# A change to a kernel

A Trainium2 kernel in Tile. Each change is traced through the code before it is run; then its result is given, and at the end why.

## The inputs

From the reference program:

~~~python
D_MODEL = 1024
BATCH = 1
SEQ = 256
DEPTH = 1
PLE_DIM = 256
ATTN_HEADS = 8
HEAD_DIM = 64
ATTN_WIDTH = ATTN_HEADS * HEAD_DIM
MOBA_BLOCK = 256
MOBA_TOPK = 3
Q_CHUNK = 128
REL_BUCKETS = 32
REL_MAX_DIST = 128
SSM_WIDTH = 512
SSM_GROUP = 16
SSM_GROUPS = SSM_WIDTH // SSM_GROUP
SSM_STATE = 64
DT_MIN = 1e-3
DT_MAX = 1e-1
IN_SIZES = (ATTN_WIDTH, ATTN_WIDTH, ATTN_WIDTH, ATTN_WIDTH,
            SSM_WIDTH, SSM_WIDTH,
            D_MODEL, D_MODEL)
IN_WIDTH = sum(IN_SIZES)
IN_SPLITS = tuple(int(s) for s in np.cumsum(IN_SIZES)[:-1])
DEEPNORM_ALPHA = (2.0 * DEPTH) ** 0.25
DEEPNORM_BETA = (8.0 * DEPTH) ** -0.25
LN_EPS = 1e-5
kernel_name = "moba_s5_gated_hybrid_deepnorm"
_drawn_inputs = setup_inputs
def setup_inputs(seed: int = 0) -> dict:
    key = jax.random.key(seed)
    ks = jax.random.split(key, 20)
    f32 = jnp.float32
    def nrm(k, shape, scale):
        return scale * jax.random.normal(k, shape, f32)
    n = jnp.arange(SSM_STATE, dtype=f32)
    return {
        'x': nrm(ks[0], (BATCH, SEQ, D_MODEL), 1.0),
        'p': nrm(ks[1], (DEPTH, BATCH, SEQ, PLE_DIM), 1.0),
        'w_in': nrm(ks[2], (DEPTH, D_MODEL, IN_WIDTH), D_MODEL ** -0.5),
        'w_attn_proj': nrm(ks[3], (DEPTH, ATTN_WIDTH, D_MODEL), ATTN_WIDTH ** -0.5),
        'w_ssm_proj': nrm(ks[4], (DEPTH, SSM_WIDTH, D_MODEL), SSM_WIDTH ** -0.5),
        'w_out': nrm(ks[5], (DEPTH, D_MODEL, D_MODEL), DEEPNORM_BETA * D_MODEL ** -0.5),
        'ssm_a_re': -0.5 * jnp.exp(nrm(ks[6], (DEPTH, SSM_GROUPS, SSM_STATE), 0.05)),
        'ssm_a_im': math.pi * n + nrm(ks[7], (DEPTH, SSM_GROUPS, SSM_STATE), 0.01),
        'ssm_log_dt': jax.random.uniform(ks[8], (DEPTH, SSM_GROUPS), f32,
                                         math.log(DT_MIN), math.log(DT_MAX)),
        'ssm_b_re': nrm(ks[9], (DEPTH, SSM_GROUPS, SSM_STATE, SSM_GROUP), (2 * SSM_GROUP) ** -0.5),
        'ssm_b_im': nrm(ks[10], (DEPTH, SSM_GROUPS, SSM_STATE, SSM_GROUP), (2 * SSM_GROUP) ** -0.5),
        'ssm_c_re': nrm(ks[11], (DEPTH, SSM_GROUPS, SSM_GROUP, SSM_STATE), SSM_STATE ** -0.5),
        'ssm_c_im': nrm(ks[12], (DEPTH, SSM_GROUPS, SSM_GROUP, SSM_STATE), SSM_STATE ** -0.5),
        'ssm_d': nrm(ks[13], (DEPTH, SSM_WIDTH), 1.0),
        'w_glu': nrm(ks[14], (DEPTH, SSM_WIDTH, 2 * SSM_WIDTH), SSM_WIDTH ** -0.5),
        'w_ple_gate': nrm(ks[15], (DEPTH, D_MODEL, D_MODEL), D_MODEL ** -0.5),
        'w_ple_proj': nrm(ks[16], (DEPTH, PLE_DIM, D_MODEL), PLE_DIM ** -0.5),
        'ln_g': 1.0 + nrm(ks[17], (DEPTH, D_MODEL), 0.02),
        'ln_b': nrm(ks[18], (DEPTH, D_MODEL), 0.02),
        'rel_bias': nrm(ks[19], (REL_BUCKETS, ATTN_HEADS), 0.5),
    }
def setup_inputs(seed=0):
    import zlib
    import numpy as np
    out = dict(_drawn_inputs(seed))
    spreads = {}
    factors = {'ssm_a_re': 64.0,
     'ssm_a_im': 64.0,
     'ssm_log_dt': 64.0,
     'ssm_b_re': 64.0,
     'ssm_b_im': 64.0,
     'ssm_c_re': 64.0,
     'ssm_c_im': 64.0,
     'ln_g': 8.237,
     'ln_b': 8.331,
     'rel_bias': 4.79}
    for name, (base, spread) in spreads.items():
        noise = np.random.default_rng([zlib.crc32(name.encode()), seed]).standard_normal(out[name].shape)
        drawn = base * np.exp(spread * noise) if base else spread * noise
        out[name] = __import__('jax').numpy.asarray(drawn.astype(out[name].dtype))
    for name, factor in factors.items():
        out[name] = (out[name] * factor).astype(out[name].dtype)
    return out
~~~

## The kernel

This version passes the check below.

~~~python
import math
from contextlib import ExitStack
import numpy as np
import concourse.bass as bass
import concourse.tile as tile
from concourse import mybir
from concourse._compat import with_exitstack
F32 = mybir.dt.float32
F32R = mybir.dt.float32r
BF16 = mybir.dt.bfloat16
I32 = mybir.dt.int32
AF = mybir.ActivationFunctionType
ALU = mybir.AluOpType
AX = mybir.AxisListType
P = 128
S = 256
D = 1024
KD = D // P
H = 8
L = 4
NJ = S // L
GP = 16
NPH = 5 + NJ
ALPHA = 2.0 ** 0.25
EPS = 1e-5
NEG = -1.0e30
NWARM = 9
MAGIC = 12582912.0
LOG2E = 1.4426950408889634
LN2_HI = 0.693359375
LN2_LO = -2.12194440e-4
TP1 = 6.28125
TP2 = float((np.float32(2 * math.pi - TP1).view(np.uint32) & np.uint32(0xFFFFF000)).view(np.float32))
TP3 = 2 * math.pi - TP1 - TP2
INV2PI = 1.0 / (2 * math.pi)
TWO_PI = float(np.nextafter(np.float32(2 * math.pi), np.float32(0)))
C_ID, C_MK, C_J, C_OH = 0, P, P + 8, P + 8 + NPH
C_W = C_OH + 384
def bc(ap, axis, n):
    dims = [list(d) for d in ap.ap]
    dims.insert(axis, [0, n])
    return bass.AP(tensor=ap.tensor, offset=ap.offset, ap=dims)
@with_exitstack
def hybrid_layer_kernel(ctx: ExitStack, tc, xT, x, pT, w_in, w_ap, w_sp, w_out, par, bp, cp,
                        dsk, w_glu, w_pg, w_pp, lng, lnb, relb, cst, out):
    nc = tc.nc
    V, A, G, PE = nc.vector, nc.scalar, nc.gpsimd, nc.tensor
    pool = ctx.enter_context(tc.tile_pool(name="sb", bufs=1))
    ps = ctx.enter_context(tc.tile_pool(name="ps", bufs=1, space=bass.MemoryType.PSUM))
    dr = ctx.enter_context(tc.tile_pool(name="dr", bufs=1, space=bass.MemoryType.DRAM))
    cnt = [0]
    def T(shape, tag, dt=F32, bufs=1, nm=None):
        cnt[0] += 1
        return pool.tile(list(shape), dt, name=f"{nm or tag}_{cnt[0]}", tag=tag, bufs=bufs)
    def PS(tag, bufs):
        cnt[0] += 1
        return ps.tile([P, 512], F32, name=f"{tag}_{cnt[0]}", tag=tag, bufs=bufs)
    def acc():
        return PS("acc", 4)
    def aux():
        return PS("aux", 4)
    cs = T([P, C_W], "cst")
    ident = cs[:, C_ID:C_ID + P]
    mask = cs[:, C_MK:C_MK + 8]
    jmul = cs[:, C_J:C_J + NPH]
    onehot = cs[0:33, C_OH:C_OH + 384]
    NRAW, NHI, NLO = 5, 3, 3
    units = []
    def add_units(w, k, c0, n):
        v = w.rearrange("(k p) n -> p k n", p=P)
        for k0 in range(0, k // P, 2):
            units.append(v[:, k0:k0 + 2, c0:c0 + n])
    COL = dict(q=0, k=512, v=1024, za=1536, u=2048, zs=2560, ga=3072, gs=4096)
    raw, hi, lo = {}, {}, {}
    st = dict(load=0, split=0)
    def load_next(pieces=1):
        i = st["load"]
        if i >= len(units):
            return
        st["load"] += 1
        t = T([P, 2, 512], "raw", bufs=NRAW)
        for k in range(pieces):
            w = 2 // pieces
            nc.sync.dma_start(t[:, k * w:k * w + w], units[i][:, k * w:k * w + w])
        raw[i] = t
    tail_w = {}
    def split_next(pieces=1):
        i = st["split"]
        if i >= len(units):
            return
        st["split"] += 1
        r = raw.pop(i)
        j = i - (len(units) - 4)
        if j < 0:
            h = T([P, 2, 512], "whi", F32R, NHI)
            l = T([P, 2, 512], "wlo", F32R, NLO)
        else:
            if j == 0:
                tail_w.update(h0=T([P, 2, 2, 512], "xh", F32R), h1=T([P, 2, 2, 512], "xl", F32R),
                              l0=T([P, 2, 2, 512], "tb", F32R), l1=T([P, 2, 2, 512], "sc", F32R))
            h, l = tail_w[f"h{j // 2}"][:, j % 2], tail_w[f"l{j // 2}"][:, j % 2]
        for k in range(pieces):
            w = 2 // pieces
            sl = slice(k * w, k * w + w)
            A.activation(h[:, sl], r[:, sl], AF.Copy)
            V.tensor_sub(l[:, sl], r[:, sl], h[:, sl].bitcast(F32))
        hi[i], lo[i] = h, l
    def mm(o, a, b, start, stop):
        return PE.matmul(o, a, b, start=start, stop=stop, skip_group_check=True)
    add_units(w_in, D, COL["u"], 512)
    add_units(w_in, D, COL["za"], 512)
    add_units(w_in, D, COL["zs"], 512)
    add_units(w_in, D, COL["q"], 512)
    add_units(w_in, D, COL["k"], 512)
    add_units(w_in, D, COL["v"], 512)
    for n in range(2):
        add_units(w_in, D, COL["ga"] + 512 * n, 512)
    for n in range(2):
        add_units(w_in, D, COL["gs"] + 512 * n, 512)
    for n in range(2):
        add_units(w_ap, 512, 512 * n, 512)
    for n in range(2):
        add_units(w_glu, 512, 512 * n, 512)
    for n in range(2):
        add_units(w_pg, D, 512 * n, 512)
    for n in range(2):
        add_units(w_pp, 256, 512 * n, 512)
    for n in range(2):
        add_units(w_sp, 512, 512 * n, 512)
    wo = w_out.rearrange("(k p) n -> p k n", p=P)
    for k0 in (0, 4):
        for n in range(2):
            for kk in (0, 2):
                units.append(wo[:, k0 + kk:k0 + kk + 2, 512 * n:512 * n + 512])
    ctx.enter_context(tc.manual_schedule(engines={mybir.EngineType.PE}))
    wz = T([P, 512], "B0", BF16)
    V.memset(wz, 0.0)
    wp = aux()
    for _ in range(NWARM):
        mm(wp, wz[:, 0:P], wz, True, True)
    nc.scalar.preload_act_table_set("silu_and_others")
    xh = T([P, KD, S], "xh", F32R)
    xl = T([P, KD, S], "xl", F32R)
    xs = T([P, KD, S], "sc")
    pr = T([P, 3, GP], "par")
    for c in range(4):
        t = T([P, 2, 512], "raw", bufs=NRAW)
        raw[c] = t
        for k in range(2):
            kk = 2 * c + k
            nc.sync.dma_start(t[:, k], units[c][:, k])
            nc.sync.dma_start(xs[:, kk], xT[:, kk])
            A.activation(xh[:, kk], xs[:, kk], AF.Copy)
            V.tensor_sub(xl[:, kk], xs[:, kk], xh[:, kk].bitcast(F32))
        if c < 2:
            split_next(2)
        if c == 0:
            nc.sync.dma_start(pr, par)
    st["load"] = 4
    load_next()
    nc.sync.dma_start(cs, cst)
    br = T([P, 2, GP, 16], "brw")
    nc.sync.dma_start(br, bp)
    cr = T([P, 2, GP, 16], "crw")
    nc.sync.dma_start(cr, cp)
    dk = T([P, 4], "dk")
    rb = T([33, 8], "rb")
    V.memset(rb, NEG)
    ptr = T([P, 2, S], "Ct")
    ph = T([P, 2, S], "ph", F32R)
    pl = T([P, 2, S], "pl", F32R)
    def small_loads():
        nc.sync.dma_start(dk, dsk)
        nc.sync.dma_start(rb[0:32, :], relb)
        nc.sync.dma_start(ptr, pT)
        G.tensor_scalar(ph, ptr, 1.0, None, op0=ALU.mult)
        G.tensor_sub(pl, ptr, ph.bitcast(F32))
    qT = T([P, 4, S], "qT")
    kT = T([P, 4, S], "kT")
    vN = T([P, 2, 512], "vN")
    zaT = T([P, 4, S], "zaT")
    zs = T([P, 2, 512], "zs")
    ta = {}
    def sm(nm, w=1, dt=F32):
        sh = [P, GP] if w == 1 else [P, GP, w]
        return T(sh, nm, dt)
    st5 = {}
    def expm(x, nm):
        xc = sm(nm + "xc")
        V.tensor_scalar(xc, x, -88.0, 88.0, op0=ALU.max, op1=ALU.min)
        t = sm(nm + "t")
        V.tensor_scalar(t, xc, LOG2E, MAGIC + 127.0, op0=ALU.mult, op1=ALU.add)
        kf = sm(nm + "k")
        V.tensor_scalar(kf, t, MAGIC + 127.0, None, op0=ALU.subtract)
        r = sm(nm + "r")
        V.scalar_tensor_tensor(r, kf, -LN2_HI, xc, op0=ALU.mult, op1=ALU.add)
        V.scalar_tensor_tensor(r, kf, -LN2_LO, r, op0=ALU.mult, op1=ALU.add)
        p2 = sm(nm + "p")
        V.tensor_scalar(p2.bitcast(I32), t.bitcast(I32), 23, None, op0=ALU.logical_shift_left)
        q = sm(nm + "q")
        V.tensor_scalar(q, r, 1.0 / 5040, None, op0=ALU.mult)
        for c in (1.0 / 720, 1.0 / 120, 1.0 / 24, 1.0 / 6, 0.5, 1.0):
            V.scalar_tensor_tensor(q, q, c, r, op0=ALU.add, op1=ALU.mult)
        return p2, q
    are, aim, ldt = pr[:, 0, :], pr[:, 1, :], pr[:, 2, :]
    hpi = T([P, 1], "hpi")
    V.memset(hpi, math.pi / 2)
    def s5_scalars():
        p2, q = expm(ldt, "e1")
        dt = sm("dt")
        V.scalar_tensor_tensor(dt, q, 1.0, p2, op0=ALU.add, op1=ALU.mult)
        xa = sm("xa")
        V.tensor_mul(xa, dt, are)
        ang = sm("ang")
        V.tensor_mul(ang, dt, aim)
        p2, q = expm(xa, "e2")
        em1 = sm("em1")
        V.tensor_mul(em1, p2, q)
        V.scalar_tensor_tensor(em1, p2, -1.0, em1, op0=ALU.add, op1=ALU.add)
        mg = sm("mg", 5)
        V.memset(mg[:, :, 0], 1.0)
        V.scalar_tensor_tensor(mg[:, :, 1], q, 1.0, p2, op0=ALU.add, op1=ALU.mult)
        V.tensor_mul(mg[:, :, 2], mg[:, :, 1], mg[:, :, 1])
        V.tensor_mul(mg[:, :, 3], mg[:, :, 2], mg[:, :, 1])
        V.tensor_mul(mg[:, :, 4], mg[:, :, 2], mg[:, :, 2])
        st5.update(em1=em1, mg=mg, ang=ang)
    def s5_angles():
        ang = st5["ang"]
        n = sm("an")
        V.tensor_scalar(n, ang, INV2PI, MAGIC, op0=ALU.mult, op1=ALU.add)
        V.tensor_scalar(n, n, MAGIC, None, op0=ALU.subtract)
        r = sm("ar")
        V.scalar_tensor_tensor(r, n, -TP1, ang, op0=ALU.mult, op1=ALU.add)
        V.scalar_tensor_tensor(r, n, -TP2, r, op0=ALU.mult, op1=ALU.add)
        V.scalar_tensor_tensor(r, n, -TP3, r, op0=ALU.mult, op1=ALU.add)
        fh = sm("fh")
        V.tensor_scalar(fh, r, INV2PI, 1536.0, op0=ALU.mult, op1=ALU.add)
        V.tensor_scalar(fh, fh, 1536.0, None, op0=ALU.subtract)
        fl = sm("fl")
        V.scalar_tensor_tensor(fl, fh, -TP1, r, op0=ALU.mult, op1=ALU.add)
        V.scalar_tensor_tensor(fl, fh, -TP2, fl, op0=ALU.mult, op1=ALU.add)
        V.scalar_tensor_tensor(fl, fh, -TP3, fl, op0=ALU.mult, op1=ALU.add)
        V.tensor_scalar(fl, fl, INV2PI, None, op0=ALU.mult)
        hr = sm("hr")
        V.tensor_scalar(hr, r, 0.5, None, op0=ALU.mult)
        st5.update(fh=fh, fl=fl, hr=hr)
    def s5_phases():
        fh, fl = st5["fh"], st5["fl"]
        d = sm("A0", NPH)
        l = sm("A1", NPH)
        jb = bc(jmul, 1, GP)
        G.tensor_mul(d, bc(fh, 2, NPH), jb)
        V.tensor_mul(l, bc(fl, 2, NPH), jb)
        n = sm("B0", NPH)
        V.tensor_add(n, d, l)
        V.tensor_scalar(n, n, MAGIC, MAGIC, op0=ALU.add, op1=ALU.subtract)
        V.tensor_sub(d, d, n)
        V.tensor_add(d, d, l)
        si = sm("sn", NPH)
        co = sm("co", NPH)
        ab = sm("B1", NPH)
        V.scalar_tensor_tensor(ab, d, -1.0, d, op0=ALU.mult, op1=ALU.max)
        hs = sm("hs")
        A.activation(si, d, AF.Sin, scale=TWO_PI)
        A.activation(co, ab, AF.Sin, scale=-TWO_PI, bias=hpi)
        A.activation(hs, st5["hr"], AF.Sin)
        st5.update(si=si, co=co, hs=hs)
    def s5_abar():
        si, co, hs, mg, em1 = (st5[k] for k in ("si", "co", "hs", "mg", "em1"))
        ar = sm("Ar", 5)
        ai = sm("Ai", 5)
        V.tensor_mul(ar, mg, co[:, :, 0:5])
        V.tensor_mul(ai, mg, si[:, :, 0:5])
        nr = sm("nr")
        V.scalar_tensor_tensor(nr, hs, -2.0, hs, op0=ALU.mult, op1=ALU.mult)
        V.tensor_mul(nr, nr, mg[:, :, 1])
        V.tensor_add(nr, nr, em1)
        ni = ai[:, :, 1]
        den = sm("den")
        t = sm("dent")
        V.tensor_mul(den, are, are)
        V.tensor_mul(t, aim, aim)
        V.tensor_add(den, den, t)
        V.reciprocal(den, den)
        fr = sm("fr")
        fi = sm("fi")
        V.tensor_mul(fr, nr, are)
        V.tensor_mul(t, ni, aim)
        V.tensor_add(fr, fr, t)
        V.tensor_mul(fr, fr, den)
        V.tensor_mul(fi, ni, are)
        V.tensor_mul(t, nr, aim)
        V.tensor_sub(fi, fi, t)
        V.tensor_mul(fi, fi, den)
        b = sm("bb", 32).rearrange("p g (r c) -> p r g c", r=2)
        t2 = sm("bt", 16)
        frb, fib = bc(fr, 2, 16), bc(fi, 2, 16)
        V.tensor_mul(b[:, 0], br[:, 0], frb)
        V.tensor_mul(t2, br[:, 1], fib)
        V.tensor_sub(b[:, 0], b[:, 0], t2)
        V.tensor_mul(b[:, 1], br[:, 1], frb)
        V.tensor_mul(t2, br[:, 0], fib)
        V.tensor_add(b[:, 1], b[:, 1], t2)
        bd = T([P, 2, GP, 32], "Bbd")
        G.memset(bd, 0.0)
        for g2 in range(2):
            rw = slice(64 * g2, 64 * g2 + 64)
            G.tensor_scalar(bd[rw, :, :, 16 * g2:16 * g2 + 16], b[rw], 1.0, None, op0=ALU.mult)
        st5.update(Ar=ar, Ai=ai, b=b, bd=bd)
    def s5_bt(part):
        b = st5["b"]
        o = st5[f"Bt{part}"] = T([P, 8, 2, 4, 16], f"A{part}")
        t = T([P, 2, 8, 4, 16], f"B{part}")
        for r in range(2):
            g = slice(8 * r, 8 * r + 8)
            ar = bc(st5["Ar"][:, g, 0:4], 3, 16)
            ai = bc(st5["Ai"][:, g, 0:4], 3, 16)
            b0, b1 = bc(b[:, part, g], 2, 4), bc(b[:, 1 - part, g], 2, 4)
            e = (G, V)[part]
            e.tensor_mul(o[:, :, r], b0, ar)
            e.tensor_mul(t[:, r], b1, ai)
            (e.tensor_add if part else e.tensor_sub)(o[:, :, r], o[:, :, r], t[:, r])
    def s5_btT(part):
        src = st5[f"Bt{part}"]
        dst = T([P, 8, P], f"BT{part}")
        for hf in range(2):
            p_ = aux()
            for i in range(4):
                gpp = 4 * hf + i
                PE.transpose(p_[:, i * P:(i + 1) * P],
                             src[:, gpp].rearrange("p r n c -> p (r n c)"), ident)
            A.activation(dst[:, 4 * hf:4 * hf + 4, :].rearrange("p a b -> p (a b)"), p_, AF.Copy)
        st5[f"BT{part}"] = dst
    def s5_ca(part):
        ar = bc(st5["Ar"], 3, 16)
        ai = bc(st5["Ai"], 3, 16)
        c0, c1 = bc(cr[:, 0], 2, 5), bc(cr[:, 1], 2, 5)
        if part == 0:
            o = st5["CA0"] = T([P, GP, 5, 16], "C0")
            t = T([P, GP, 5, 16], "Ct")
            G.tensor_mul(o, c0, ar)
            G.tensor_mul(t, c1, ai)
            G.tensor_sub(o, o, t)
        else:
            n_ = T([P, 2, GP, 16], "bb", nm="ncr")
            G.tensor_scalar(n_, cr, -1.0, None, op0=ALU.mult)
            o = st5["CA1"] = T([P, GP, 5, 16], "C1")
            t = T([P, GP, 5, 16], "Ct")
            G.tensor_mul(o, bc(n_[:, 1], 2, 5), ar)
            G.tensor_mul(t, bc(n_[:, 0], 2, 5), ai)
            G.tensor_add(o, o, t)
    def s5_kbm(hf):
        if hf == 0:
            st5["kp"] = aux()
        p_ = st5["kp"]
        bd = st5["bd"]
        for t in range(2 * hf, 2 * hf + 2):
            for gpt in range(4):
                gp = 4 * t + gpt
                for part in range(2):
                    mm(p_[32 * gpt:32 * gpt + 32, 64 * t:64 * t + 64], bd[:, part, gp, :],
                       st5[f"CA{part}"][:, gp, 0:4, :].rearrange("p n c -> p (n c)"),
                       part == 0, part == 1)
    def s5_kbd():
        p_ = st5["kp"]
        kb = st5["Kbd"] = T([P, 4, 4, P], "Kbd")
        V.tensor_tensor(out=kb.rearrange("p t u (g c) -> p (t u) g c", c=16),
                        in0=bc(p_[:, 0:256].rearrange("p (tu c) -> p tu c", c=16), 2, 8),
                        in1=bc(bc(mask, 1, 16), 3, 16), op=ALU.mult)
        for t in range(4):
            V.scalar_tensor_tensor(kb[:, t, 0, :], ident, dk[:, t:t + 1], kb[:, t, 0, :],
                                   op0=ALU.mult, op1=ALU.add)
    def s5_cabd(part):
        o = st5[f"CAb{part}"] = T([P, GP, 4, 32], f"CAb{part}")
        G.memset(o, 0.0)
        for g2 in range(2):
            rw = slice(64 * g2, 64 * g2 + 64)
            A.activation(o[rw, :, :, 16 * g2:16 * g2 + 16], st5[f"CA{part}"][rw, :, 1:5, :], AF.Copy)
    uT = T([P, 4, L, NJ], "uT")
    U = T([P, 8, 2, NJ], "U")
    scr = dr.tile([512, L, NJ], F32, name="scr_u")
    def s5_bounce():
        nc.sync.dma_start(scr.rearrange("(t q) l j -> q t (l j)", q=P),
                            uT.rearrange("q t l j -> q t (l j)"))
        v = scr.rearrange("(r m c) l j -> r l c m j", r=2, c=16)
        for r in range(2):
            for l in range(L):
                b0 = 64 * r + 16 * (L - 1 - l)
                nc.sync.dma_start(U[b0:b0 + 16].rearrange("c a g j -> c (a g) j"), v[r, l])
    def s5_xm(part, hf):
        if hf == 0:
            st5["xo"] = [aux(), aux()]
        o = st5["xo"]
        for gpp in range(4 * hf, 4 * hf + 4):
            for r in range(2):
                rw = slice(64 * r, 64 * r + 64)
                for g2 in range(2):
                    co = slice(64 * g2, 64 * g2 + 64)
                    mm(o[r][co, 64 * gpp:64 * gpp + 64], st5[f"BT{part}"][rw, gpp, co],
                       U[rw, gpp, g2, :], True, True)
    def s5_x(part):
        o = st5["xo"]
        if part == 0:
            st5["Xr"] = T([P, GP, NJ], "A0")
            st5["Xi"] = T([P, GP, NJ], "A1")
            G.memset(st5["Xr"][:, :, 0:1], 0.0)
            G.memset(st5["Xi"][:, :, 0:1], 0.0)
        for r in range(2):
            g = slice(8 * r, 8 * r + 8)
            x_ = o[r].rearrange("p (m j) -> p m j", j=NJ)[:, :, 0:NJ - 1]
            c, s = st5["co"][:, g, 6:5 + NJ], st5["si"][:, g, 6:5 + NJ]
            xr, xi = st5["Xr"][:, g, 1:NJ], st5["Xi"][:, g, 1:NJ]
            if part == 0:
                V.tensor_mul(xr, x_, c)
                V.tensor_mul(xi, x_, s)
            else:
                t0 = T([P, 8, NJ], "B0")[:, :, 1:NJ]
                t1 = T([P, 8, NJ], "B1")[:, :, 1:NJ]
                V.tensor_mul(t0, x_, s)
                G.tensor_add(xr, xr, t0)
                V.tensor_mul(t1, x_, c)
                G.tensor_sub(xi, t1, xi)
    def s5_scan():
        m4 = T([P, GP, NJ], "B0")
        G.tensor_scalar(m4[:, :, 1:NJ], bc(st5["mg"][:, :, 4], 2, NJ - 1), 1.0, None, op0=ALU.mult)
        G.memset(m4[:, :, 0:1], 0.0)
        f = "p g j -> p (g j)"
        for k in ("Xr", "Xi"):
            V.tensor_tensor_scan(st5[k].rearrange(f), m4.rearrange(f), st5[k].rearrange(f), 0.0,
                                 op0=ALU.mult, op1=ALU.add)
    def s5_h(hf):
        if hf == 0:
            st5["Hr"] = T([P, GP, NJ], "BT0")
            st5["Hi"] = T([P, GP, NJ], "BT1")
        g = slice(8 * hf, 8 * hf + 8)
        c = st5["co"][:, g, 5:5 + NJ]
        s = st5["si"][:, g, 5:5 + NJ]
        xr, xi = st5["Xr"][:, g], st5["Xi"][:, g]
        hr, hi_ = st5["Hr"][:, g], st5["Hi"][:, g]
        t0 = T([P, 8, NJ], "B1")
        V.tensor_mul(hr, xr, c)
        V.tensor_mul(t0, xi, s)
        G.tensor_sub(hr, hr, t0)
        t1 = T([P, 8, NJ], "Ct")
        V.tensor_mul(hi_, xi, c)
        V.tensor_mul(t1, xr, s)
        G.tensor_add(hi_, hi_, t1)
    yh = []
    yl = []
    def s5_yt(t):
        p_ = st5[f"yp{t}"] = aux()
        kb = st5["Kbd"]
        for tau in range(4):
            n = (4 - tau) * NJ
            mm(p_[:, tau * NJ:4 * NJ], kb[:, t, tau, :],
               uT[:, t, 0:4 - tau, :].rearrange("p l j -> p (l j)"), tau == 0, False)
    def s5_y(t):
        p_ = st5[f"yp{t}"]
        for l in range(L):
            for gpt in range(4):
                gp = 4 * t + gpt
                for part, hk in ((0, "Hr"), (1, "Hi")):
                    mm(p_[32 * gpt:32 * gpt + 32, l * NJ:(l + 1) * NJ],
                       st5[f"CAb{part}"][:, gp, l, :], st5[hk][:, gp, :], False, l == 3 and part == 1)
        if t == 0:
            st5["y"] = T([P, 4, S], "U")
            yh.append(T([P, 4, S], "sn", F32R))
            yl.append(T([P, 4, S], "co", F32R))
        y = st5["y"]
        A.activation(y[:, t, :].rearrange("p (j l) -> p l j", l=L),
                     p_[:, 0:256].rearrange("p (l j) -> p l j", l=L), AF.Gelu)
        A.activation(yh[0][:, t, :], y[:, t, :], AF.Copy)
        V.tensor_sub(yl[0][:, t, :], y[:, t, :], yh[0][:, t, :].bitcast(F32))
    tb = T([P, H, 256], "tb")
    sc = T([P, H, 384], "sc")
    nmx = T([P, H, 2], "nmx")
    sm_ = T([P, H, 2], "sms")
    def a_bias():
        p_ = aux()
        mm(p_[0:8, 0:384], rb, onehot, True, True)
        r8 = T([8, 384], "pt", bufs=2)
        A.activation(r8, p_[0:8, 0:384], AF.Copy)
        rs = dr.tile([8, 384], F32, name="scr_r")
        nc.sync.dma_start(rs, r8)
        nc.sync.dma_start(tb, bass.AP(tensor=rs.tensor, offset=rs.offset,
                                        ap=[[1, P], [384, H], [1, 256]]))
    def rev(h, last, n):
        a = tb[:, h, :]
        return bass.AP(tensor=a.tensor, offset=a.offset + last, ap=[list(a.ap[0]), [-1, n]])
    def a_scores(hp):
        b = [aux(), aux()]
        for q in range(2):
            for i in range(2):
                rw = slice(64 * i, 64 * i + 64)
                if q == 0:
                    mm(b[i][:, 0:128], qT[rw, hp, 0:128], kT[rw, hp, 0:128], True, True)
                else:
                    mm(b[i][:, 128:384], qT[rw, hp, 128:256], kT[rw, hp, :], True, True)
        for q in range(2):
            for i in range(2):
                h = 2 * hp + i
                sl, last, n = ((slice(0, 128), 127, 128), (slice(128, 384), 255, 256))[q]
                V.tensor_tensor_reduce(out=sc[:, h, sl], in0=b[i][:, sl], in1=rev(h, last, n),
                                       scale=1.0, scalar=-3.0e38, op0=ALU.add, op1=ALU.max,
                                       accum_out=nmx[:, h, q:q + 1])
    def a_exp(h):
        if h % 4 == 0:
            V.tensor_scalar(nmx[:, h:h + 4], nmx[:, h:h + 4], -1.0, None, op0=ALU.mult)
        A.activation(sc[:, h, 0:128], sc[:, h, 0:128], AF.Exp, bias=nmx[:, h, 0:1],
                     accum_out=sm_[:, h, 0:1])
        A.activation(sc[:, h, 128:384], sc[:, h, 128:384], AF.Exp, bias=nmx[:, h, 1:2],
                     accum_out=sm_[:, h, 1:2])
        if h % 4 == 3:
            V.reciprocal(sm_[:, h - 3:h + 1], sm_[:, h - 3:h + 1])
            for g in range(h - 3, h + 1):
                G.tensor_scalar(sc[:, g, 0:128], sc[:, g, 0:128], sm_[:, g, 0:1], None, op0=ALU.mult)
                G.tensor_scalar(sc[:, g, 128:384], sc[:, g, 128:384], sm_[:, g, 1:2], None, op0=ALU.mult)
    aT = {}
    def a_tr(h):
        p_ = aux()
        PE.transpose(p_[:, 0:128], sc[:, h, 0:128], ident)
        PE.transpose(p_[:, 128:256], sc[:, h, 128:256], ident)
        PE.transpose(p_[:, 256:384], sc[:, h, 256:384], ident)
        t = aT[h] = T([P, 384], "pt", bufs=2)
        A.activation(t, p_[:, 0:384], AF.Copy)
    gh, gl = [], []
    def a_out(hp):
        p_ = aux()
        for i in range(2):
            h = 2 * hp + i
            t = aT[h]
            rw = slice(64 * i, 64 * i + 64)
            mm(p_[rw, 0:256], vN[:, 0, 64 * h:64 * h + 64], t[:, 0:256], True, False)
            mm(p_[rw, 128:256], vN[:, 1, 64 * h:64 * h + 64], t[:, 256:384], False, True)
        if hp == 0:
            gh.append(T([P, 4, S], "qT", F32R))
            gl.append(T([P, 4, S], "kT", F32R))
        g = T([P, S], "gf", bufs=2)
        V.scalar_tensor_tensor(g, p_[:, 0:256], 0.5, zaT[:, hp, :], op0=ALU.mult, op1=ALU.mult)
        A.activation(gh[0][:, hp, :], g, AF.Copy)
        V.tensor_sub(gl[0][:, hp, :], g, gh[0][:, hp, :].bitcast(F32))
    steps = []
    def t_chunk(nk, xop, evac):
        st_ = {}
        def step(i, k0, first, last):
            def f(u):
                if first:
                    st_["a"] = [acc(), acc()]
                xh_, xl_ = xop()
                for k in range(2):
                    kk = k0 + k
                    for a_, b_, z in ((hi[u], xh_, 0), (hi[u], xl_, 1), (lo[u], xh_, 2)):
                        for m in range(4):
                            o = st_["a"][m // 2][:, 256 * (m % 2):256 * (m % 2) + 256]
                            mm(o, a_[:, k, m * P:(m + 1) * P], b_[:, kk, :],
                               first and k == 0 and z == 0 and m % 2 == 0,
                               last and k == 1 and z == 2)
            return f
        for i in range(nk // 2):
            steps.append([step(i, 2 * i, i == 0, i == nk // 2 - 1), None])
        steps[-1][1] = lambda: evac(st_["a"])
    def n_chunk(nk, xop, evac, st_=None, ks=None, tot=None):
        st_ = {} if st_ is None else st_
        ks = list(range(0, nk, 2)) if ks is None else ks
        tot = nk if tot is None else tot
        def step(k0):
            def f(u):
                if k0 == 0:
                    st_["a"] = [acc(), acc()]
                xh_, xl_ = xop()
                for k in range(2):
                    kk = k0 + k
                    for s in range(2):
                        sl = slice(P * s, P * s + P)
                        o = st_["a"][s]
                        mm(o, xh_[:, kk, sl], hi[u][:, k, :], kk == 0, False)
                        mm(o, xl_[:, kk, sl], hi[u][:, k, :], False, False)
                        mm(o, xh_[:, kk, sl], lo[u][:, k, :], False, kk == tot - 1)
            return f
        for k0 in ks:
            steps.append([step(k0), None])
        steps[-1][1] = lambda: evac(st_["a"])
    xop = lambda: (xh, xl)
    def ev_u(a):
        for m in range(4):
            A.activation(uT[:, m], a[m // 2][:, 256 * (m % 2):256 * (m % 2) + 256]
                         .rearrange("p (j l) -> p l j", l=L), AF.Copy)
    def ev_za(a):
        for i in range(2):
            z = zaT[:, 2 * i:2 * i + 2, :].rearrange("p a s -> p (a s)")
            A.activation(z, a[i], AF.Tanh, scale=0.5)
            V.scalar_tensor_tensor(z, z, 1.0, a[i], op0=ALU.add, op1=ALU.mult)
    def ev_zs(a):
        for s in range(2):
            A.activation(zs[:, s, :], a[s], AF.Tanh, scale=0.5)
            V.scalar_tensor_tensor(zs[:, s, :], zs[:, s, :], 1.0, a[s], op0=ALU.add, op1=ALU.mult)
    def ev_q(a):
        for i in range(2):
            A.activation(qT[:, 2 * i:2 * i + 2, :].rearrange("p a s -> p (a s)"), a[i], AF.Copy,
                         scale=0.125)
    def ev_k(a):
        for i in range(2):
            A.activation(kT[:, 2 * i:2 * i + 2, :].rearrange("p a s -> p (a s)"), a[i], AF.Copy)
    def ev_v(a):
        for s in range(2):
            A.activation(vN[:, s, :], a[s], AF.Copy)
    late = {}
    def ev_tanh(get):
        def f(a):
            t = get()
            for s in range(2):
                A.activation(t[:, s, :], a[s], AF.Tanh, scale=0.5)
        return f
    def new(key, tag, shape=(P, 2, 512), dt=F32):
        def f():
            late[key] = T(shape, tag, dt, nm=key)
            return late[key]
        return f
    t_chunk(8, xop, ev_u)
    t_chunk(8, xop, ev_za)
    t_chunk(8, xop, ev_zs)
    t_chunk(8, xop, ev_q)
    t_chunk(8, xop, ev_k)
    n_chunk(8, xop, ev_v)
    t_chunk(8, xop, ev_tanh(lambda: ta.setdefault(0, T([P, 2, 512], "Bbd"))))
    t_chunk(8, xop, ev_tanh(lambda: ta.setdefault(1, T([P, 2, 512], "A0"))))
    t_chunk(8, xop, ev_tanh(new("ts0", "C0")))
    t_chunk(8, xop, ev_tanh(new("ts1", "C1")))
    def ev_ya(n):
        def f(a):
            for s in range(2):
                V.scalar_tensor_tensor(ta[n][:, s, :], ta[n][:, s, :], 1.0, a[s],
                                       op0=ALU.add, op1=ALU.mult)
        return f
    for n in range(2):
        t_chunk(4, lambda: (gh[0], gl[0]), ev_ya(n))
    def ev_glu(n):
        def f(a):
            if n == 0:
                g = late["ga"] = T([P, 2, 512], "uT", nm="gluA")
                for s in range(2):
                    A.activation(g[:, s, :], a[s], AF.Copy, scale=0.25)
            else:
                g = late["gb"] = T([P, 2, 512], "U", nm="gluB")
                for s in range(2):
                    A.activation(g[:, s, :], a[s], AF.Tanh, scale=0.5)
                    V.scalar_tensor_tensor(g[:, s, :], g[:, s, :], 1.0, late["ga"][:, s, :],
                                           op0=ALU.add, op1=ALU.mult)
                    V.tensor_mul(g[:, s, :], g[:, s, :], zs[:, s, :])
                late["sh"] = T([P, 4, S], "Ct", F32R, nm="sh")
                late["sl"] = T([P, 4, S], "A1", F32R, nm="sl")
                for s in range(2):
                    h_ = late["sh"][:, 2 * s:2 * s + 2, :].rearrange("p k s -> p (k s)")
                    A.activation(h_, g[:, s, :], AF.Copy)
                    V.tensor_sub(late["sl"][:, 2 * s:2 * s + 2, :].rearrange("p k s -> p (k s)"),
                                 g[:, s, :], h_.bitcast(F32))
        return f
    for n in range(2):
        t_chunk(4, lambda: (yh[0], yl[0]), ev_glu(n))
    n_chunk(8, xop, ev_tanh(new("tg0", "CAb0", (P, 2, 512))))
    n_chunk(8, xop, ev_tanh(new("tg1", "CAb1", (P, 2, 512))))
    def ev_pp(n):
        def f(a):
            tg = late[f"tg{n}"]
            xb = late["xb"]
            for s in range(2):
                G.tensor_scalar(tg[:, s, :], tg[:, s, :], 0.5, 0.5, op0=ALU.mult, op1=ALU.add)
                V.tensor_mul(tg[:, s, :], tg[:, s, :], a[s])
                G.tensor_add(xb[:, s, 512 * n:512 * n + 512], xb[:, s, 512 * n:512 * n + 512],
                             tg[:, s, :])
        return f
    for n in range(2):
        n_chunk(2, lambda: (ph, pl), ev_pp(n))
    def ev_ys(n):
        def f(a):
            t = late[f"ts{n}"]
            mh = late[f"mh{n}"] = T([P, 4, S], ("BT0", "qT")[n], F32R)
            ml = late[f"ml{n}"] = T([P, 4, S], ("BT1", "kT")[n], F32R)
            for s in range(2):
                V.scalar_tensor_tensor(t[:, s, :], t[:, s, :], 1.0, a[s], op0=ALU.add, op1=ALU.mult)
                V.tensor_add(ta[n][:, s, :], ta[n][:, s, :], t[:, s, :])
                h_ = mh[:, 2 * s:2 * s + 2, :].rearrange("p k s -> p (k s)")
                l_ = ml[:, 2 * s:2 * s + 2, :].rearrange("p k s -> p (k s)")
                A.activation(h_, ta[n][:, s, :], AF.Copy, scale=0.5)
                V.scalar_tensor_tensor(l_, ta[n][:, s, :], 0.5, h_.bitcast(F32), op0=ALU.mult,
                                       op1=ALU.subtract)
        return f
    for n in range(2):
        t_chunk(4, lambda: (late["sh"], late["sl"]), ev_ys(n))
    nmain = len(steps)
    def load_x():
        late["xb"] = T([P, 2, D], "Kbd", nm="xb")
        nc.sync.dma_start(late["xb"], x.rearrange("(s p) d -> p s d", p=P))
        for s in range(2):
            G.tensor_scalar(late["xb"][:, s, :], late["xb"][:, s, :], ALPHA, None, op0=ALU.mult)
        late["g"] = T([P, D], "B0", nm="lng")
        late["b"] = T([P, D], "B1", nm="lnb")
        nc.sync.dma_start(late["g"], bass.AP(tensor=lng.tensor, offset=lng.offset, ap=[[0, P], [1, D]]))
        nc.sync.dma_start(late["b"], bass.AP(tensor=lnb.tensor, offset=lnb.offset, ap=[[0, P], [1, D]]))
        late["eps"] = T([P, 1], "eps")
        V.memset(late["eps"], EPS)
    order = {
        0: [s5_scalars, s5_angles, s5_phases],
        1: [s5_abar], 3: [small_loads],
        2: [lambda: s5_bt(0), lambda: s5_bt(1)],
        4: [s5_bounce, a_bias],
        5: [lambda: s5_ca(0), lambda: s5_ca(1)],
        12: [lambda: s5_cabd(0), lambda: s5_cabd(1)],
        44: [load_x],
    }
    def at(i, *f):
        order.setdefault(i, []).extend(f)
    at(14, lambda: s5_btT(0))
    at(15, lambda: s5_btT(1))
    at(17, lambda: s5_xm(0, 0))
    at(18, lambda: s5_xm(0, 1), lambda: s5_x(0))
    at(19, lambda: s5_xm(1, 0))
    at(20, lambda: s5_xm(1, 1), lambda: s5_x(1), s5_scan, lambda: s5_h(0), lambda: s5_h(1))
    for hp in range(4):
        at(21 + hp, lambda hp=hp: a_scores(hp))
        at(23 + hp, lambda hp=hp: a_exp(2 * hp), lambda hp=hp: a_exp(2 * hp + 1))
    at(26, lambda: s5_kbm(0))
    at(27, lambda: s5_kbm(1), s5_kbd)
    for hp in range(4):
        at(27 + hp, lambda hp=hp: a_tr(2 * hp), lambda hp=hp: a_tr(2 * hp + 1))
        at(28 + hp, lambda hp=hp: a_out(hp))
    for t in range(4):
        at(33 + 2 * t, lambda t=t: s5_yt(t))
        at(34 + 2 * t, lambda t=t: s5_y(t))
    pend = None
    for i, (f, ev) in enumerate(steps):
        with tc.high_priority():
            load_next()
            if pend is not None:
                pend()
                pend = None
            split_next()
        f(i)
        for fn in order.pop(i, []):
            fn()
        pend = ev
    pend()
    assert not order
    yo = [[acc(), acc()], [acc(), acc()]]
    yo2 = aux()
    def wo_mm(u, kk, n, s, c0=0, c1=512, pin=False):
        sl = slice(P * s, P * s + P)
        o = (yo2 if c0 else yo[s][n])[:, 0:c1 - c0]
        for k in range(2):
            k_ = kk + k
            mh, ml = late[f"mh{k_ // 4}"], late[f"ml{k_ // 4}"]
            h_, l_ = hi[u][:, k, c0:c1], lo[u][:, k, c0:c1]
            ins = mm(o, mh[:, k_ % 4, sl], h_, k_ == 0, False)
            if pin:
                tc.keep_in_program_order(ins)
                pin = False
            mm(o, ml[:, k_ % 4, sl], h_, False, False)
            mm(o, mh[:, k_ % 4, sl], l_, False, k_ == 7)
    xb = late["xb"]
    stat = [T([P, 4, 6], f"st{s}") for s in range(2)]
    mv = [T([P, 2], f"mv{s}") for s in range(2)]
    rs = [T([P, 1], f"rs{s}") for s in range(2)]
    nm = [T([P, 1], f"nm{s}") for s in range(2)]
    def ln_in(s, n, c0=0, c1=512):
        sl = slice(512 * n + c0, 512 * n + c1)
        V.tensor_tensor(out=xb[:, s, sl], in0=(yo2 if c0 else yo[s][n])[:, 0:c1 - c0], in1=xb[:, s, sl], op=ALU.add)
        for c in range(512 * n + c0, 512 * n + c1, 256):
            V.bn_stats(out=stat[s][:, c // 256, :], in_=xb[:, s, c:c + 256])
    def ln_out(s):
        V.bn_aggr(out=mv[s], in_=stat[s])
        A.activation(rs[s], mv[s][:, 1:2], AF.Sqrt, bias=late["eps"])
        first = True
        for sl in (slice(0, 512), slice(512, 768)):
            V.scalar_tensor_tensor(xb[:, s, sl], xb[:, s, sl], mv[s][:, 0:1], late["g"][:, sl],
                                   op0=ALU.subtract, op1=ALU.mult)
            if first:
                first = False
                V.reciprocal(rs[s], rs[s])
                V.scalar_tensor_tensor(nm[s], mv[s][:, 0:1], -1.0, rs[s], op0=ALU.mult, op1=ALU.mult)
                sp = slice(768, 1024)
                A.activation(xb[:, s, sp], xb[:, s, sp], AF.Identity, scale=rs[s], bias=nm[s])
                G.tensor_mul(xb[:, s, sp], xb[:, s, sp], late["g"][:, sp])
                G.tensor_add(xb[:, s, sp], xb[:, s, sp], late["b"][:, sp])
            V.scalar_tensor_tensor(xb[:, s, sl], xb[:, s, sl], rs[s], late["b"][:, sl],
                                   op0=ALU.mult, op1=ALU.add)
            nc.sync.dma_start(out[P * s:P * s + P, sl], xb[:, s, sl])
        nc.scalar.dma_start(out[P * s:P * s + P, sp], xb[:, s, sp])
    def wo_seq(kks, *a):
        pin = True
        for uu, kk in kks:
            wo_mm(uu, kk, *a, pin=pin)
            pin = False
    u = nmain
    for n in range(2):
        for kk in (0, 2):
            load_next()
            split_next()
            wo_mm(u, kk, n, 0)
            if n:
                wo_mm(u, kk, n, 1, 0, 256)
                wo_mm(u, kk, n, 1, 256, 512)
            else:
                wo_mm(u, kk, n, 1)
            u += 1
    load_next()
    split_next()
    split_next()
    for n in range(2):
        wo_seq([(u + 2 * n, 4), (u + 2 * n + 1, 6)], n, 0)
        ln_in(0, n)
    ln_out(0)
    wo_seq([(u, 4), (u + 1, 6)], 0, 1)
    ln_in(1, 0)
    for c in (0, 256):
        wo_seq([(u + 2, 4), (u + 3, 6)], 1, 1, c, c + 256)
        ln_in(1, 1, c, c + 256)
    ln_out(1)
def _constants():
    c = np.zeros((P, C_W), np.float32)
    c[:, C_ID:C_ID + P] = np.eye(P, dtype=np.float32)
    c[:, C_MK:C_MK + 8] = (np.arange(P)[:, None] // 16 == np.arange(8)[None]).astype(np.float32)
    c[:, C_J:C_J + NPH] = np.concatenate([np.arange(5), L * np.arange(NJ)]).astype(np.float32)
    for j in range(384):
        d = j - 127
        if d < 0:
            b = 32
        elif d < 16:
            b = d
        else:
            b = min(31, 16 + int(math.log(d / 16) / math.log(8) * 16))
        c[b, C_OH + j] = 1.0
    return c
def _layout(i):
    a = lambda t: np.ascontiguousarray(np.asarray(t))
    x = a(i["x"])[0]
    gp = lambda t: t.reshape(GP, P).T
    ldt = np.broadcast_to(a(i["ssm_log_dt"])[0][:, None], (32, 64))
    par = np.stack([gp(a(i["ssm_a_re"])[0]), gp(a(i["ssm_a_im"])[0]), gp(ldt)], axis=1)
    gb = lambda t: t.reshape(GP, P, 16).transpose(1, 0, 2)
    bp = np.stack([gb(a(i["ssm_b_re"])[0]), gb(a(i["ssm_b_im"])[0])], axis=1)
    gc = lambda t: gb(t.transpose(0, 2, 1))
    cp = np.stack([gc(a(i["ssm_c_re"])[0]), gc(a(i["ssm_c_im"])[0])], axis=1)
    return dict(
        xT=a(x.T.reshape(KD, P, S).transpose(1, 0, 2)), x=a(x),
        pT=a(a(i["p"])[0, 0].T.reshape(2, P, S).transpose(1, 0, 2)),
        w_in=a(i["w_in"])[0], w_ap=a(i["w_attn_proj"])[0], w_sp=a(i["w_ssm_proj"])[0],
        w_out=a(i["w_out"])[0], par=a(par), bp=a(bp), cp=a(cp),
        dsk=a(a(i["ssm_d"])[0].reshape(4, P).T), w_glu=a(i["w_glu"])[0],
        w_pg=a(i["w_ple_gate"])[0], w_pp=a(i["w_ple_proj"])[0],
        lng=a(i["ln_g"]), lnb=a(i["ln_b"]), relb=a(i["rel_bias"]), cst=_constants())
def kernel(**inputs):
    import concourse.bacc as _bacc
    from concourse.bass_utils import run_bass_kernel_spmd as _run
    nc = _bacc.Bacc("TRN2", target_bir_lowering=False, num_devices=1)
    arrays = {f"in_{k}": v for k, v in _layout(inputs).items()}
    args = [nc.dram_tensor(k, v.shape, mybir.dt.from_np(v.dtype), kind="ExternalInput").ap()
            for k, v in arrays.items()]
    args.append(nc.dram_tensor("out_x", (S, D), F32, kind="ExternalOutput").ap())
    with tile.TileContext(nc, schedule_with_timeline_sim=True) as tc:
        hybrid_layer_kernel(tc, *args)
    r = _run(nc, [arrays], core_ids=[0])
    return r.results[0]["out_x"].reshape(1, S, D)
~~~

## The check

Each version is built for the chip and then run in the instruction-level simulator with its race detector on. The run must end, and the outputs must be finite and agree with the reference within bounds. A version can fail by a data race, a semaphore race, a deadlock, NaN or inf, wrong values, a read of memory that it has not written, or a refusal by the build. The simulator fills memory that was never written with NaN and refuses most reads of bytes that still belong to an earlier tile. Tile gives a tile its slot at its first write; tiles of one tag take their slots in the order in which the code first writes them, while other ready work may be reordered; a deadlock over slots is found when the kernel is built.

## Change 1, to the kernel above

~~~diff
--- before.py
+++ after.py
@@ -171,7 +171,6 @@
     pl = T([P, 2, S], "pl", F32R)
     def small_loads():
         nc.sync.dma_start(dk, dsk)
-        nc.sync.dma_start(rb[0:32, :], relb)
         nc.sync.dma_start(ptr, pT)
         G.tensor_scalar(ph, ptr, 1.0, None, op0=ALU.mult)
         G.tensor_sub(pl, ptr, ph.bitcast(F32))
@@ -477,6 +476,7 @@
     sm_ = T([P, H, 2], "sms")
     def a_bias():
         p_ = aux()
+        nc.sync.dma_start(rb[0:32, :], relb)
         mm(p_[0:8, 0:384], rb, onehot, True, True)
         r8 = T([8, 384], "pt", bufs=2)
         A.activation(r8, p_[0:8, 0:384], AF.Copy)
@@ -503,18 +503,19 @@
                 V.tensor_tensor_reduce(out=sc[:, h, sl], in0=b[i][:, sl], in1=rev(h, last, n),
                                        scale=1.0, scalar=-3.0e38, op0=ALU.add, op1=ALU.max,
                                        accum_out=nmx[:, h, q:q + 1])
-    def a_exp(h):
-        if h % 4 == 0:
-            V.tensor_scalar(nmx[:, h:h + 4], nmx[:, h:h + 4], -1.0, None, op0=ALU.mult)
-        A.activation(sc[:, h, 0:128], sc[:, h, 0:128], AF.Exp, bias=nmx[:, h, 0:1],
-                     accum_out=sm_[:, h, 0:1])
-        A.activation(sc[:, h, 128:384], sc[:, h, 128:384], AF.Exp, bias=nmx[:, h, 1:2],
-                     accum_out=sm_[:, h, 1:2])
-        if h % 4 == 3:
-            V.reciprocal(sm_[:, h - 3:h + 1], sm_[:, h - 3:h + 1])
-            for g in range(h - 3, h + 1):
-                G.tensor_scalar(sc[:, g, 0:128], sc[:, g, 0:128], sm_[:, g, 0:1], None, op0=ALU.mult)
-                G.tensor_scalar(sc[:, g, 128:384], sc[:, g, 128:384], sm_[:, g, 1:2], None, op0=ALU.mult)
+    def a_exp(hp):
+        hs = slice(2 * hp, 2 * hp + 2)
+        V.tensor_scalar(nmx[:, hs], nmx[:, hs], -1.0, None, op0=ALU.mult)
+        qs = (slice(0, 128), slice(128, 384))
+        for h in range(2 * hp, 2 * hp + 2):
+            for q in range(2):
+                A.activation(sc[:, h, qs[q]], sc[:, h, qs[q]], AF.Exp, bias=nmx[:, h, q:q + 1],
+                             accum_out=sm_[:, h, q:q + 1])
+        V.reciprocal(sm_[:, hs], sm_[:, hs])
+        for h in range(2 * hp, 2 * hp + 2):
+            for q in range(2):
+                G.tensor_scalar(sc[:, h, qs[q]], sc[:, h, qs[q]], sm_[:, h, q:q + 1], None,
+                                op0=ALU.mult)
     aT = {}
     def a_tr(h):
         p_ = aux()
@@ -699,34 +700,39 @@
         nc.sync.dma_start(late["b"], bass.AP(tensor=lnb.tensor, offset=lnb.offset, ap=[[0, P], [1, D]]))
         late["eps"] = T([P, 1], "eps")
         V.memset(late["eps"], EPS)
-    order = {
-        0: [s5_scalars, s5_angles, s5_phases],
-        1: [s5_abar], 3: [small_loads],
-        2: [lambda: s5_bt(0), lambda: s5_bt(1)],
-        4: [s5_bounce, a_bias],
-        5: [lambda: s5_ca(0), lambda: s5_ca(1)],
-        12: [lambda: s5_cabd(0), lambda: s5_cabd(1)],
-        44: [load_x],
-    }
+    order = {}
     def at(i, *f):
         order.setdefault(i, []).extend(f)
-    at(14, lambda: s5_btT(0))
-    at(15, lambda: s5_btT(1))
-    at(17, lambda: s5_xm(0, 0))
-    at(18, lambda: s5_xm(0, 1), lambda: s5_x(0))
-    at(19, lambda: s5_xm(1, 0))
-    at(20, lambda: s5_xm(1, 1), lambda: s5_x(1), s5_scan, lambda: s5_h(0), lambda: s5_h(1))
+    def hp_(f):
+        def g():
+            with tc.high_priority():
+                f()
+        return g
+    at(0, *[hp_(f) for f in (s5_scalars, s5_angles, s5_phases)])
+    at(1, hp_(s5_abar))
+    at(2, lambda: s5_bt(0), lambda: s5_bt(1))
+    at(4, s5_bounce)
+    at(5, a_bias, lambda: s5_ca(0), lambda: s5_ca(1))
+    at(6, small_loads)
+    at(12, lambda: s5_cabd(0), lambda: s5_cabd(1))
+    at(16, lambda: s5_btT(0))
+    at(17, lambda: s5_btT(1))
+    at(19, lambda: s5_xm(0, 0))
+    at(20, lambda: s5_xm(0, 1), lambda: s5_x(0))
+    at(21, lambda: s5_xm(1, 0))
+    at(22, lambda: s5_xm(1, 1), lambda: s5_x(1), s5_scan, lambda: s5_h(0), lambda: s5_h(1))
     for hp in range(4):
-        at(21 + hp, lambda hp=hp: a_scores(hp))
-        at(23 + hp, lambda hp=hp: a_exp(2 * hp), lambda hp=hp: a_exp(2 * hp + 1))
-    at(26, lambda: s5_kbm(0))
-    at(27, lambda: s5_kbm(1), s5_kbd)
+        at(23 + hp, lambda hp=hp: a_scores(hp))
+        at(24 + hp, lambda hp=hp: a_exp(hp))
+    at(27, lambda: s5_kbm(0))
+    at(28, lambda: s5_kbm(1), s5_kbd)
     for hp in range(4):
-        at(27 + hp, lambda hp=hp: a_tr(2 * hp), lambda hp=hp: a_tr(2 * hp + 1))
-        at(28 + hp, lambda hp=hp: a_out(hp))
+        at(29 + hp, lambda hp=hp: a_tr(2 * hp), lambda hp=hp: a_tr(2 * hp + 1))
+        at(30 + hp, lambda hp=hp: a_out(hp))
     for t in range(4):
-        at(33 + 2 * t, lambda t=t: s5_yt(t))
-        at(34 + 2 * t, lambda t=t: s5_y(t))
+        at(34 + 2 * t, lambda t=t: s5_yt(t))
+        at(35 + 2 * t, lambda t=t: s5_y(t))
+    at(44, load_x)
     pend = None
     for i, (f, ev) in enumerate(steps):
         with tc.high_priority():
~~~

### Trace

1. Hunks in order.
   - `small_loads` loses the `rb[0:32, :]` load.
   - `a_bias` gains that load ahead of its matmul.
   - `a_exp` now takes a head pair `hp` and works on `nmx`, `sm_` and `sc` for two heads.
   - `order` is rebuilt. `a_bias` goes 4→5, `small_loads` 3→6, and `s5_btT`/`s5_xm`/`s5_x`/`s5_h` move 2 later. Scores go to 23..26, exp to 24..27, `s5_kbm` to 27/28, `a_tr` to 29..32, `a_out` to 30..33, `s5_yt`/`s5_y` to 34..41.
   - `s5_scalars`, `s5_angles`, `s5_phases` and `s5_abar` run under high priority.
   - Tags touched include Ct, Bbd, A0, A1, BT0, BT1, qT, kT, pt, aux.

2. `rb`: who writes it before the matmul? `V.memset(rb, NEG)` covers all 33 rows. The DMA then overwrites rows 0 to 31, and row 32 keeps NEG. The matmul `mm(p_[0:8, 0:384], rb, onehot, ...)` follows both writes in the code, so Tile's RAW and WAW tracking orders them. `onehot` lies in `cs`, loaded at the start. `tb` is filled at step 5 and first read at 23. Closed.

3. Step numbering, needed for everything else:
   - u 0-3, za 4-7, zs 8-11, q 12-15, k 16-19, v 20-23.
   - ga0 24-27, ga1 28-31, gs0 32-35, gs1 36-39.
   - w_ap 40-43, glu 44-47, pg 48-55, pp 56-57, sp 58-61.
   - `nmain` is 62, and an evacuation runs at the start of the step after its chunk. The highest key in `order` is 44, so `assert not order` holds.

4. Tag Ct (one slot). `ptr` is created early but now first written at 6, after both `t` tiles of `s5_ca` at 5. Can it be read as another tile's bytes? The slot goes at the first write: ca(0)'s `t`, ca(1)'s `t`, then `ptr`. The DMA into `ptr` waits for the GpSimd add of ca(1). That add needs `n_`, `Ar`, `Ai` and `cr`. `cr` was loaded in the preamble, so no input of it sits behind `ptr` on the sync queue. `ph` and `pl` read `ptr` right after, and the next Ct tile is `t1` at 22. No cycle.
   `dk` arrives at 6 and is read in `s5_kbd` at 28.

5. `a_exp`, first trip hp=0 at step 24: scores(0) ran at 23 and wrote `nmx[:, 0:2, 0:2]`. The negation covers heads 0 and 1 once. Exp for q=0 uses columns 0:128 and bias `nmx[:, h, 0:1]`; q=1 uses 128:384. Sums fill `sm_[:, 0:2, 0:2]` before the reciprocal. Last trip hp=3 at step 27: heads 6 and 7, scored at 26. Every head is negated, inverted and scaled exactly once. GpSimd touches only `sc` and `sm_`, both SBUF. The local name `hs` shadows nothing used there. Values match the old form.

6. Attention inputs: qT is evacuated at 16, kT at 20, vN at 24. Scores begin at 23 and `a_out` at 30, all after. `gh` takes tag qT and `gl` kT at step 30; the last score read is at 26. `gh` is used from 40, and `a_out(3)` is at 33.
   Within step 30 the list is `a_out(0)`, then `a_tr(2)`, `a_tr(3)`. The two pt slots holding heads 0 and 1 are therefore read before heads 2 and 3 claim them. Step 31 repeats this, and 33 holds only `a_out(3)`.

7. aux (four banks). Steps 19/20 hold two for `xo` until `s5_x(0)`; 21/22 take another two. Scores take two each at 23..26. `kp` is opened at 27 and read by `s5_kbd` at 28, before the transposes at 29. Step 34 opens `yp0`, finished at 35, and so on through `yp3` at 40/41. No step needs a fifth bank before an earlier one has its reader in the code. `kp` has its bank to itself, so no other tile's start clears its bits. On step 27, `a_exp(3)` uses no PSUM.

8. Tag Bbd: `bd` is read by `s5_kbm(1)`, now at step 28. `ta[0]` shares the tag and is first written by the evacuation of chunk 24-27, which runs at the start of step 28. So the code writes the new tile before the old one's last reader is traced. Is that an overwrite, or a deadlock?
   - Overwrite: a tile's release depends on all its accessors, the step 28 matmuls included. The Tanh into `ta[0]` must wait for them.
   - Deadlock: PE runs in program order, f(28) then kbm(1). f(28) needs two acc banks. Chunk 24 holds one pair, and the other pair is chunk 20's, evacuated at 24. It needs `hi`/`lo` of unit 28, split at step 26, ahead of the Tanh. kbm(1) needs `kp`, `CA0`, `CA1` and `bd`, all earlier.
   - The next user of ga0's acc pair is f(32), after kbm(1) on PE. Even with ScalarE halted behind the Tanh, both f(28) and kbm(1) complete.
   The wait is real but it ends. It closes on the two acc pairs and the split running two steps ahead.

9. The other shared tags.
   - A0: `Bt0` is read at 16, `Xr` written at 20 and read to 22, `ta[1]` at 32.
   - A1: `Xi` to 22, `sl` at 48.
   - BT0/BT1: read by xm up to 22, then `Hr`/`Hi` written in the same step after it; the last read is `s5_y(3)` at 41, and `mh0`/`ml0` come at 60.
   - C0: cabd at 12, kbm to 28, `ts0` at 36. C1: `ts1` at 40.
   - sn/co: the last read is in `s5_h` at 22, `yh`/`yl` at 35, used from 44.
   - U: `y` at 35, gluB at 48. uT: yt(3) at 40, gluA at 46.
   - Kbd: yt(3) at 40, `xb` at 44. CAb0: y(3) at 41, `tg0` at 52.
   None repeats the inversion of step 8.

10. High priority on the scalar functions changes which ready work runs first, not dependencies. `d` (A0), `l` (A1), `n` (B0) and `ab` (B1) are still first written before the `s5_bt` tiles, and `wz` before `n`. No sizes change, so space is untouched.

11. Weighing. The arithmetic is the same and every moved reader has its writer earlier. The riskiest new access is `ta[0]` claiming Bbd ahead of the last kbm matmuls on `bd`. The line closing it is `st_["a"] = [acc(), acc()]` over four banks, with unit 28 already split. A remaining risk is how the scheduler treats a high-priority write whose slot is not yet free. A pass is the forecast.

Verdict before the run: it passes the check (chance of passing: 83 in 100).

### Result

The version passed the check.

## Why change 1 passed

A near version read memory that it had not written, or went out of bounds:

~~~text
RuntimeError: Attempt to read data for sbuf tensor nmx_34_157 (id: 38) accessed memory that's partially uninitialized
~~~

From that version to this one:

~~~diff
--- before.py
+++ after.py
@@ -504,16 +504,17 @@
                                        scale=1.0, scalar=-3.0e38, op0=ALU.add, op1=ALU.max,
                                        accum_out=nmx[:, h, q:q + 1])
-    def a_exp(h):
-        if h % 4 == 0:
-            V.tensor_scalar(nmx[:, h:h + 4], nmx[:, h:h + 4], -1.0, None, op0=ALU.mult)
-        A.activation(sc[:, h, 0:128], sc[:, h, 0:128], AF.Exp, bias=nmx[:, h, 0:1],
-                     accum_out=sm_[:, h, 0:1])
-        A.activation(sc[:, h, 128:384], sc[:, h, 128:384], AF.Exp, bias=nmx[:, h, 1:2],
-                     accum_out=sm_[:, h, 1:2])
-        if h % 4 == 3:
-            V.reciprocal(sm_[:, h - 3:h + 1], sm_[:, h - 3:h + 1])
-            for g in range(h - 3, h + 1):
-                G.tensor_scalar(sc[:, g, 0:128], sc[:, g, 0:128], sm_[:, g, 0:1], None, op0=ALU.mult)
-                G.tensor_scalar(sc[:, g, 128:384], sc[:, g, 128:384], sm_[:, g, 1:2], None, op0=ALU.mult)
+    def a_exp(hp):
+        hs = slice(2 * hp, 2 * hp + 2)
+        V.tensor_scalar(nmx[:, hs], nmx[:, hs], -1.0, None, op0=ALU.mult)
+        qs = (slice(0, 128), slice(128, 384))
+        for h in range(2 * hp, 2 * hp + 2):
+            for q in range(2):
+                A.activation(sc[:, h, qs[q]], sc[:, h, qs[q]], AF.Exp, bias=nmx[:, h, q:q + 1],
+                             accum_out=sm_[:, h, q:q + 1])
+        V.reciprocal(sm_[:, hs], sm_[:, hs])
+        for h in range(2 * hp, 2 * hp + 2):
+            for q in range(2):
+                G.tensor_scalar(sc[:, h, qs[q]], sc[:, h, qs[q]], sm_[:, h, q:q + 1], None,
+                                op0=ALU.mult)
     aT = {}
     def a_tr(h):
@@ -723,5 +724,5 @@
     for hp in range(4):
         at(23 + hp, lambda hp=hp: a_scores(hp))
-        at(24 + hp, lambda hp=hp: a_exp(2 * hp), lambda hp=hp: a_exp(2 * hp + 1))
+        at(24 + hp, lambda hp=hp: a_exp(hp))
     at(27, lambda: s5_kbm(0))
     at(28, lambda: s5_kbm(1), s5_kbd)
~~~

The place that could most easily break is the negation of `nmx`. `order[24]` is filled as `a_exp(0)` then `a_scores(1)`, because the loop adds the `24 + hp` exp of pair 0 before the `23 + hp` scores of pair 1. When exp of pair 0 is traced, only `nmx[:, 0:2]` has been written, by the scores at step 23. The new line `V.tensor_scalar(nmx[:, hs], nmx[:, hs], -1.0, ...)` with `hs = slice(2 * hp, 2 * hp + 2)` reads exactly that.

The near version had the same timetable but called `a_exp(2 * hp)`, whose `h % 4 == 0` branch negates `nmx[:, h:h + 4]`. At step 24 that reads heads 2 and 3, whose `accum_out` writes come later in the same list. The message names an `nmx` tensor as partially uninitialized. Heads 6 and 7 would meet the same order at step 26.

The original kernel carried the four-head block safely: scores sat at `21 + hp` and exp at `23 + hp`, so heads 0 to 3 were scored by step 22 and heads 4 to 7 by step 24, before the negations at 23 and 25.

The rule comes from the code's order and the message: each byte that a `V` instruction reads from a tile needs an earlier write in the traced code, since dependencies do not pull a later write forward.

On a chip. No chip run of this version is shown, and a pass in the simulator leaves that open.

The trace in hindsight. The forecast was right. Step 5 decided it: each pair is negated only after its own scores, at steps 23 and 24 for pair 0 and 26 and 27 for pair 3. It did not set down that within step 24 `a_exp(0)` precedes `a_scores(1)`, the order that makes the two-head width necessary. Steps 3, 6, 7 and 9 recount correctly. Step 8 found a real inversion on tag `Bbd`, which the passing version has; the pass settles that the build finds no deadlock there. The doubt in step 11, over a high-priority write whose slot is not yet free, is settled for this build too.

To carry over. When a consumer that handles several heads in one instruction is moved nearer its per-pair producer, compare the slice it reads with what has been written by then, including the append order inside one `order` entry.
